# Streaming the first input and the first FFN weight parts in column pairs, with the opening norm's transposes, squares and warm-up matmuls re-timed

A Trainium2 kernel in Tile, reviewed for correctness before it was run.

## The reference

~~~python
import math
import jax, jax.numpy as jnp
from jax import lax
import numpy as np
D_MODEL = 1024
BATCH = 1
SEQ = 256
DEPTH = 2
N_A_LAYERS = DEPTH // 2
N_B_LAYERS = DEPTH - N_A_LAYERS
D_FF = 2816
A_HEADS = 8
A_KEY_DIM = 128
A_VAL_DIM = D_MODEL // A_HEADS
A_FORGET_DIM = A_HEADS * A_KEY_DIM
A_VAL_WIDTH = A_HEADS * A_VAL_DIM
A_IN_WIDTH = 2 * A_FORGET_DIM + 2 * A_VAL_WIDTH
A_CHUNK = 64
B_WINDOWS = (128, 512, 2048)
B_DILATIONS = (1, 4, 16)
B_GROUPS = 3
B_HEADS = 16
B_HEAD_DIM = D_MODEL // B_HEADS
B_QKV_WIDTH = B_GROUPS * B_HEADS * B_HEAD_DIM
B_BLOCK = 128
NUM_BUCKETS = 32
MAX_DISTANCE = 2048
EPS = 1e-6
kernel_name = 'yoco_hgrn2_dilated_macaron'
def _rms(x, gain):
    xf = x.astype(jnp.float32)
    y = xf * lax.rsqrt(jnp.mean(xf * xf, axis=-1, keepdims=True) + EPS)
    return (y * gain.astype(jnp.float32)).astype(x.dtype)
def _swiglu(h, w_in, w_out):
    gate, up = jnp.split(h @ w_in, 2, axis=-1)
    return (jax.nn.silu(gate) * up) @ w_out
def _lower_bounds(lb_logits):
    p = jax.nn.softmax(lb_logits.astype(jnp.float32), axis=0)
    return jnp.cumsum(p, axis=0)[:-1]
def _hgrn2(h, w_in, lb, out_gain, w_out):
    bsz, seq, _ = h.shape
    n_chunks = seq // A_CHUNK
    f32 = jnp.float32
    q, f, i, g = jnp.split(h @ w_in, [A_FORGET_DIM, 2 * A_FORGET_DIM, 2 * A_FORGET_DIM + A_VAL_WIDTH], axis=-1)
    log_f = jnp.logaddexp(jnp.log(lb), jnp.log1p(-lb) + jax.nn.log_sigmoid(f.astype(f32)))
    k = -jnp.expm1(log_f)
    q = jax.nn.silu(q.astype(f32))
    v = i.astype(f32)
    def to_chunks(t, dh):
        return t.reshape(bsz, n_chunks, A_CHUNK, A_HEADS, dh).transpose(1, 0, 3, 2, 4)
    qc, kc, gc = (to_chunks(t, A_KEY_DIM) for t in (q, k, log_f))
    vc = to_chunks(v, A_VAL_DIM)
    causal = jnp.tril(jnp.ones((A_CHUNK, A_CHUNK), dtype=bool))
    def step(state, inp):
        qb, kb, vb, gb = inp
        cum = jnp.cumsum(gb, axis=2)
        rel = cum[:, :, :, None, :] - cum[:, :, None, :, :]
        decay = jnp.exp(jnp.where(causal[:, :, None], rel, -jnp.inf))
        scores = jnp.einsum('bhtd,bhtsd,bhsd->bhts', qb, decay, kb)
        out = (jnp.einsum('bhts,bhse->bhte', scores, vb)
               + jnp.einsum('bhtd,bhde->bhte', qb * jnp.exp(cum), state))
        last = cum[:, :, -1, :]
        state = (jnp.exp(last)[..., None] * state
                 + jnp.einsum('bhsd,bhse->bhde', kb * jnp.exp(last[:, :, None, :] - cum), vb))
        return state, out
    state0 = jnp.zeros((bsz, A_HEADS, A_KEY_DIM, A_VAL_DIM), f32)
    _, o = lax.scan(step, state0, (qc, kc, vc, gc))
    o = o.transpose(1, 0, 3, 2, 4).reshape(bsz, seq, A_HEADS, A_VAL_DIM)
    o = _rms(o, out_gain) * jax.nn.silu(g.astype(f32)).reshape(bsz, seq, A_HEADS, A_VAL_DIM)
    return o.reshape(bsz, seq, A_VAL_WIDTH).astype(h.dtype) @ w_out
def _t5_bucket(dist):
    dist = np.asarray(dist, np.int32)
    max_exact = NUM_BUCKETS // 2
    large = max_exact + (np.log(np.maximum(dist, 1) / max_exact)
                         / math.log(MAX_DISTANCE / max_exact) * (NUM_BUCKETS - max_exact)).astype(np.int32)
    large = np.minimum(large, NUM_BUCKETS - 1)
    return np.where(dist < max_exact, dist, large).astype(np.int32)
def _band_static(window, dilation):
    nq = B_BLOCK // dilation
    wd = window // dilation
    nj = wd + nq
    m = np.arange(nj)[None, :] - np.arange(nq)[:, None]
    band = (m >= 0) & (m <= wd)
    bucket = _t5_bucket((wd - np.clip(m, 0, wd)) * dilation)
    return band, bucket
def _shared_kv(x, kv_norm, w_kv, k_gain):
    bsz, seq, _ = x.shape
    kv = (_rms(x, kv_norm) @ w_kv).reshape(bsz, seq, 2, B_GROUPS, B_HEADS, B_HEAD_DIM)
    k = _rms(kv[:, :, 0], k_gain[:, None, :])
    v = kv[:, :, 1]
    k_pads = [jnp.pad(k[:, :, g], ((0, 0), (w, 0), (0, 0), (0, 0))) for g, w in enumerate(B_WINDOWS)]
    v_pads = [jnp.pad(v[:, :, g], ((0, 0), (w, 0), (0, 0), (0, 0))) for g, w in enumerate(B_WINDOWS)]
    return k_pads, v_pads
def _dilated_attention(h, w_q, q_gain, w_o, k_pads, v_pads, rel_bias):
    bsz, seq, _ = h.shape
    n_blocks = seq // B_BLOCK
    f32 = jnp.float32
    q = (h @ w_q).reshape(bsz, seq, B_GROUPS, B_HEADS, B_HEAD_DIM)
    q = _rms(q, q_gain[:, None, :]) * (B_HEAD_DIM ** -0.5)
    q_groups = [q[:, :, g] for g in range(B_GROUPS)]
    statics = [_band_static(w, d) for w, d in zip(B_WINDOWS, B_DILATIONS)]
    biases = [rel_bias[bucket][..., g * B_HEADS:(g + 1) * B_HEADS].transpose(2, 0, 1).astype(f32)
              for g, (_, bucket) in enumerate(statics)]
    def block(b):
        start = b * B_BLOCK
        outs, lses = [], []
        for g, (window, dil) in enumerate(zip(B_WINDOWS, B_DILATIONS)):
            band = statics[g][0]
            nq = B_BLOCK // dil
            nj = window // dil + nq
            qb = lax.dynamic_slice_in_dim(q_groups[g], start, B_BLOCK, axis=1).reshape(bsz, nq, dil, B_HEADS, B_HEAD_DIM)
            kb = lax.dynamic_slice_in_dim(k_pads[g], start, window + B_BLOCK, axis=1).reshape(bsz, nj, dil, B_HEADS, B_HEAD_DIM)
            vb = lax.dynamic_slice_in_dim(v_pads[g], start, window + B_BLOCK, axis=1).reshape(bsz, nj, dil, B_HEADS, B_HEAD_DIM)
            s = jnp.einsum('birhd,bjrhd->bhrij', qb, kb).astype(f32) + biases[g][None, :, None]
            pos = start - window + jnp.arange(nj)[:, None] * dil + jnp.arange(dil)[None, :]
            valid = band[None, :, :] & (pos.T >= 0)[:, None, :]
            s = jnp.where(valid[None, None], s, -jnp.inf)
            lse = jax.nn.logsumexp(s, axis=-1)
            p = jnp.exp(s - lse[..., None]).astype(vb.dtype)
            o = jnp.einsum('bhrij,bjrhd->birhd', p, vb).reshape(bsz, B_BLOCK, B_HEADS, B_HEAD_DIM)
            outs.append(o.astype(f32))
            lses.append(lse.transpose(0, 3, 2, 1).reshape(bsz, B_BLOCK, B_HEADS))
        wts = jax.nn.softmax(jnp.stack(lses), axis=0)
        o = jnp.einsum('gbqh,gbqhd->bqhd', wts, jnp.stack(outs))
        return o.reshape(bsz, B_BLOCK, B_HEADS * B_HEAD_DIM).astype(h.dtype)
    o = lax.map(block, jnp.arange(n_blocks))
    o = o.transpose(1, 0, 2, 3).reshape(bsz, seq, B_HEADS * B_HEAD_DIM)
    return o @ w_o
def setup_inputs(seed: int = 0) -> dict:
    key = jax.random.key(seed)
    ks = jax.random.split(key, 16)
    def dense(k, shape, fan_in):
        return jax.random.normal(k, shape, jnp.float32) * fan_in ** -0.5
    def gain(k, shape):
        return 1.0 + 0.1 * jax.random.normal(k, shape, jnp.float32)
    return {
        'x': jax.random.normal(ks[0], (BATCH, SEQ, D_MODEL), jnp.float32),
        'norm_gain': gain(ks[1], (DEPTH, 3, D_MODEL)),
        'ffn_w_in': dense(ks[2], (DEPTH, 2, D_MODEL, 2 * D_FF), D_MODEL),
        'ffn_w_out': dense(ks[3], (DEPTH, 2, D_FF, D_MODEL), D_FF),
        'a_w_in': dense(ks[4], (N_A_LAYERS, D_MODEL, A_IN_WIDTH), D_MODEL),
        'a_lb_logits': 0.5 * jax.random.normal(ks[5], (N_A_LAYERS + 1, A_FORGET_DIM), jnp.float32),
        'a_out_gain': gain(ks[6], (N_A_LAYERS, A_VAL_DIM)),
        'a_w_out': dense(ks[7], (N_A_LAYERS, A_VAL_WIDTH, D_MODEL), A_VAL_WIDTH),
        'kv_norm': gain(ks[8], (D_MODEL,)),
        'w_kv': dense(ks[9], (D_MODEL, 2 * B_QKV_WIDTH), D_MODEL),
        'k_gain': gain(ks[10], (B_GROUPS, B_HEAD_DIM)),
        'b_w_q': dense(ks[11], (N_B_LAYERS, D_MODEL, B_QKV_WIDTH), D_MODEL),
        'b_q_gain': gain(ks[12], (N_B_LAYERS, B_GROUPS, B_HEAD_DIM)),
        'b_w_o': dense(ks[13], (N_B_LAYERS, B_HEADS * B_HEAD_DIM, D_MODEL), B_HEADS * B_HEAD_DIM),
        'rel_bias': 0.5 * jax.random.normal(ks[14], (NUM_BUCKETS, B_GROUPS * B_HEADS), jnp.float32),
    }
def reference(x, norm_gain, ffn_w_in, ffn_w_out, a_w_in, a_lb_logits, a_out_gain, a_w_out,
              kv_norm, w_kv, k_gain, b_w_q, b_q_gain, b_w_o, rel_bias):
    lower_bounds = _lower_bounds(a_lb_logits)
    k_pads, v_pads = None, None
    for layer in range(DEPTH):
        if layer == N_A_LAYERS:
            k_pads, v_pads = _shared_kv(x, kv_norm, w_kv, k_gain)
        x = x + 0.5 * _swiglu(_rms(x, norm_gain[layer, 0]), ffn_w_in[layer, 0], ffn_w_out[layer, 0])
        h = _rms(x, norm_gain[layer, 1])
        if layer < N_A_LAYERS:
            x = x + _hgrn2(h, a_w_in[layer], lower_bounds[layer], a_out_gain[layer], a_w_out[layer])
        else:
            j = layer - N_A_LAYERS
            x = x + _dilated_attention(h, b_w_q[j], b_q_gain[j], b_w_o[j], k_pads, v_pads, rel_bias)
        x = x + 0.5 * _swiglu(_rms(x, norm_gain[layer, 2]), ffn_w_in[layer, 1], ffn_w_out[layer, 1])
    return x
_drawn_inputs = setup_inputs
def setup_inputs(seed=0):
    import zlib
    import numpy as np
    out = dict(_drawn_inputs(seed))
    spreads = {}
    factors = {'kv_norm': 2.856, 'k_gain': 3.849, 'b_q_gain': 4.094}
    for name, (base, spread) in spreads.items():
        noise = np.random.default_rng([zlib.crc32(name.encode()), seed]).standard_normal(out[name].shape)
        drawn = base * np.exp(spread * noise) if base else spread * noise
        out[name] = __import__('jax').numpy.asarray(drawn.astype(out[name].dtype))
    for name, factor in factors.items():
        out[name] = (out[name] * factor).astype(out[name].dtype)
    return out
~~~

## The kernel before

This version passed the check below.

Parts that the change does not touch are left out, as marked.

~~~python
import math
from contextlib import ExitStack
import numpy as np
import concourse.bass as bass
import concourse.tile as tile
from concourse import mybir
from concourse._compat import with_exitstack
F32 = mybir.dt.float32
F32R = mybir.dt.float32r
I32 = mybir.dt.int32
AF = mybir.ActivationFunctionType
ALU = mybir.AluOpType
AX = mybir.AxisListType
PSUM = bass.MemoryType.PSUM
DRAM = bass.MemoryType.DRAM
P = 128
S = 256
NT = S // P
D = 1024
KD = D // P
DFF = 2816
FC = DFF // 256
KF = DFF // P
NK = 2
AH = 8
NG = 3
BH = 16
HD = 64
NB = 32
EPS = 1e-6
MASKED = -(2.0**100)
WINDOWS = (128, 512, 2048)
DILATIONS = (1, 4, 16)
MAX_DISTANCE = 2048
BIAS_AT = (0, 512, 640)
BIAS_LEN = (512, 128, 128)
BT = 768
SCW = S + P
ROW_LAG = 2
LB_LAG = 20
SC_BUFS = 3
WARM = 8
DIAG_LAG = 4
FEED_LAG = 1
GATE_LAG = 3
KEEP_LAG = 12
SUM_LAG = 5
SQ0 = 2
NORM_LAG = 6
SCALE_LAG = 3
LEVEL_LAG = 3
UNIT_LAG0 = 3
UNIT_LAG = 2
SCORE_LAG = 5
VALUE_LAG = 1
BLK = 32
QUADS = (2, 8)
def _constants():
    dist = np.arange(S)
    half = NB // 2
    large = half + (
# ... lines 62 to 65 left out
    for g, (w, dil) in enumerate(zip(WINDOWS, DILATIONS)):
        for j in range(BIAS_LEN[g]):
            d = 255 - j if g == 0 else 4 * (63 - j)
            if 0 <= d <= w and d % dil == 0:
                onehot[bucket[d], BIAS_AT[g] + j] = 1.0
            else:
                onehot[NB, BIAS_AT[g] + j] = MASKED
    s = np.arange(P)[:, None] % BLK
    masks = [s == np.arange(BLK)[None, :], s == 2 * np.arange(BLK // 2)[None, :]]
    for b in QUADS:
        c = np.arange(BLK // 2)[None, :]
        same = s // (4 * b) == c // (2 * b)
        at = c // b % 2
# ... lines 79 to 83 left out
def trunk(ctx, tc, x_in, norm_gain, ffn_w_in, ffn_w_out, a_w_in, a_lb_logits, a_out_gain, a_w_out,
          kv_norm, w_kv, k_gain, b_w_q, b_q_gain, b_w_o, rel_bias, c_onehot, c_masks, c_eye, out):
    nc = tc.nc
    NOSYNC = mybir.DependencyInfo(mybir.DependencyClass.NoSync, mybir.DependencyReason.DATA)
    const = ctx.enter_context(tc.tile_pool(name="const", bufs=1))
    wraw = ctx.enter_context(tc.tile_pool(name="wraw", bufs=4))
    wsp = ctx.enter_context(tc.tile_pool(name="wsp", bufs=6))
    act = ctx.enter_context(tc.tile_pool(name="act", bufs=1))
    tmp = ctx.enter_context(tc.tile_pool(name="tmp", bufs=1))
    tmp4 = ctx.enter_context(tc.tile_pool(name="tmp4", bufs=4))
    small = ctx.enter_context(tc.tile_pool(name="small", bufs=4))
    psa = ctx.enter_context(tc.tile_pool(name="psa", bufs=4, space=PSUM))
    psm = ctx.enter_context(tc.tile_pool(name="psm", bufs=4, space=PSUM))
    def bank(name):
        return psm.tile([P, 512], F32, tag="m", name=name)
    def reverse(ap):
        step, n = ap.ap[-1]
        return bass.AP(tensor=ap.tensor, offset=ap.offset + step * (n - 1), ap=[*ap.ap[:-1], [-step, n]])
    def rows_of(v, r):
        return v.rearrange("(i r) d -> r i d", r=4)[r]
    def keep_order(first, then):
        tc.add_manual_dep(then.ins, first.ins.name, NOSYNC, reason="one accumulation group at a time in a bank")
    xT = act.tile([P, KD, S], F32, tag="res", name="res")
    first = ctx.enter_context(ExitStack())
    early = first.enter_context(tc.tile_pool(name="early", bufs=1))
    x = early.tile([P, NT, D], F32, name="x")
    ident = const.tile([P, P], F32, name="ident")
    grow = early.tile([48, P], F32, name="grow")
    for t in range(NT):
        nc.sync.dma_start(x[:, t, 0:512], x_in[t * P : (t + 1) * P, 0:512])
    nc.scalar.dma_start(ident, c_eye)
    nc.scalar.dma_start(grow, norm_gain.rearrange("l n (k p) -> (l n k) p", p=P))
    warm = early.tile([P, 512], mybir.dt.bfloat16, name="warm")
    nc.vector.memset(warm, 0.0)
    wps = bank("wps")
    for i in range(WARM):
        nc.tensor.matmul(wps, warm[:, :P], warm, start=True, stop=True)
    gT = const.tile([P, 56], F32, name="gT")
    mhalf = const.tile([P, 8], F32, name="mhalf")
    nc.gpsimd.memset(mhalf, -0.5)
    silu = early.tile([P, 8], F32, name="silu")
    nc.scalar.activation(silu, mhalf, AF.Silu)
    ones = const.tile([P, 8], F32, name="ones")
    nc.gpsimd.memset(ones, 1.0)
    def gain_of(layer, n):
        i = (layer * 3 + n) * KD
        return gT[:, i : i + KD]
    kv_gain = gT[:, 48:56]
    def gains(row, c):
# ... lines 133 to 136 left out
    pending = []
    def defer(lag, fn):
        pending.append([lag, fn])
    def run_one():
        job = min(pending, key=lambda j: j[0])
        pending.remove(job)
        job[1]()
# ... lines 144 to 152 left out
    class Halves:
        def __init__(self, pool, nk, tag):
            self.hl = pool.tile([P, nk, 2, S], F32R, tag=tag, name=tag)
            self.h, self.l = self.hl[:, :, 0, :], self.hl[:, :, 1, :]
            self.made = [0] * nk
        def put(self, ks, tokens, src, view=None):
            h, l = (view(v) if view else v[:, ks, tokens] for v in (self.h, self.l))
            nc.scalar.copy(h, src)
            nc.vector.tensor_tensor(l, src, h.bitcast(F32), op=ALU.subtract)
# ... lines 162 to 165 left out
            nc.scalar.activation(h, src, AF.Copy, scale=scale)
            nc.vector.scalar_tensor_tensor(l, src, scale, h.bitcast(F32), op0=ALU.mult, op1=ALU.subtract)
            self.made[k] += (tokens.stop - tokens.start) // P
        def need(self, k):
            while self.made[k] < NT:
                run_one()
    after_load = []
    def load_part(pieces, nk):
        raw = wraw.tile([P, NK, 512], F32, tag="raw", name="raw")
        for c0, src in pieces:
            nc.sync.dma_start(raw[:, :nk, c0 : c0 + src.shape[-1]], src)
        if after_load:
            after_load.pop()()
        wh = wsp.tile([P, NK, 512], F32R, tag="wh", name="wh")
        wl = wsp.tile([P, NK, 512], F32R, tag="wl", name="wl")
        nc.scalar.copy(wh[:, :nk, :], raw[:, :nk, :])
        nc.vector.tensor_tensor(wl[:, :nk, :], raw[:, :nk, :], wh[:, :nk, :].bitcast(F32), op=ALU.subtract)
        return wh, wl
    def accumulators():
        return [psa.tile([P, 512], F32, tag="acc", name=f"acc{t}") for t in range(NT)]
    def linear(xs, nkt, columns, consume):
        ps = accumulators()
        for k0 in range(0, nkt, NK):
            nk = min(NK, nkt - k0)
            wh, wl = load_part([(c0, v[:, k0 : k0 + nk, :]) for c0, v in columns], nk)
            for k in range(nk):
                xs.need(k0 + k)
            for t in range(NT):
                tok = slice(t * P, (t + 1) * P)
                for k in range(nk):
                    kk = k0 + k
                    nc.tensor.matmul(ps[t], xs.h[:, kk, tok], wh[:, k, :], start=kk == 0, stop=False)
                    nc.tensor.matmul(ps[t], xs.h[:, kk, tok], wl[:, k, :], start=False, stop=False)
                    nc.tensor.matmul(ps[t], xs.l[:, kk, tok], wh[:, k, :], start=False, stop=kk == nkt - 1)
                if k0 + nk == nkt:
                    consume(t, ps[t])
                tick()
    def products_T(xs, ps, k0, nk, nkt, wh, wl, consume, off=0):
        for k in range(nk):
            xs.need(k0 + k)
        for i, acc in enumerate(ps):
            opening = None
            for c in range(2):
                w = slice((2 * i + c) * P, (2 * i + c + 1) * P)
                to = acc[:, c * S : (c + 1) * S]
                for k in range(nk):
                    kk = k0 + k
                    mm = nc.tensor.matmul(to, wh[:, off + k, w], xs.h[:, kk, :], start=kk == c == 0, stop=False)
                    if kk == 0 and c == 0:
                        opening = mm
                    elif kk == 0:
                        keep_order(opening, mm)
                    nc.tensor.matmul(to, wh[:, off + k, w], xs.l[:, kk, :], start=False, stop=False)
                    nc.tensor.matmul(
                        to, wl[:, off + k, w], xs.h[:, kk, :], start=False, stop=kk == nkt - 1 and c == 1
                    )
            if k0 + nk == nkt:
                consume(i, acc.rearrange("p (c t) -> p c t", c=2))
            tick()
    def linear_T(norm, columns, spans, consume):
        xs = norm.sets[0][1]
        parts = [load_part([(c0, v[:, k0 : k0 + NK, :]) for c0, v in columns], NK) for k0 in range(0, KD, NK)]
        for i, n in [(i, n) for i in range(len(spans)) for n in range(len(parts))]:
            if n == 0:
                ps = accumulators()
            wh, wl = parts[n]
            for k in range(NK):
                xs.need(n * NK + k)
            for c, acc in zip(spans[i], ps):
                for k in range(NK):
                    kk = n * NK + k
                    w = slice(c, c + P)
                    def low():
                        nc.tensor.matmul(acc[:, 0:S], wl[:, k, w], xs.h[:, kk, :], start=False, stop=False)
                    if kk > 0:
                        low()
                    nc.tensor.matmul(
# ... lines 243 to 245 left out
                        start=kk == 0,
                        stop=kk == KD - 1,
                    )
                    if kk == 0:
                        low()
            if n + 1 == len(parts):
                norm.with_rows(lambda i=i, ps=ps: consume(i, ps))
            tick()
    def total(acc, pool, tag):
        y = pool.tile([P, S], F32, tag=tag, name=tag)
# ... lines 256 to 258 left out
    class Norm:
        def __init__(self, sets, by_token=True):
            self.spreads = by_token
            self.sets = [(g, Halves(act, KD, tag)) for g, tag in sets]
            self.fed = 0
            self.r = None
            self.by_token = None
            self.waiting = []
        def rows(self, k):
            tp = bank("tp")
            for c in range(2):
                for t in range(NT):
                    at = c * S + t * P
                    nc.tensor.transpose(tp[:, at : at + P], x[:, t, (k + c) * P : (k + c + 1) * P], ident)
            return tp.rearrange("p (c t) -> p c t", c=2)
        def feed_rows(self, k, tp):
            for g, halves in self.sets:
                for c in range(2):
                    halves.put_scaled(k + c, slice(0, S), tp[:, c, :], g[:, k + c : k + c + 1])
            def keep():
                nc.vector.tensor_copy(xT[:, k : k + 2, :], tp)
            defer(KEEP_LAG, keep)
        def square_rows(self, n, t):
            if self.fed == 0:
                self.ssq = small.tile([P, NT, 2], F32, tag="ssq", name="ssq")
            junk = tmp4.tile([P, 512], F32, tag="s5", name="junk")
# ... lines 285 to 287 left out
            if self.fed == 2 * NT:
                tot = small.tile([P, NT], F32, tag="tot", name="tot")
                nc.vector.tensor_tensor(tot, self.ssq[:, :, 0], self.ssq[:, :, 1], op=ALU.add)
                self.finish(tot)
        def feed(self, k):
            for g, halves in self.sets:
                for kk in range(k, k + 2):
                    halves.put_scaled(kk, slice(0, S), xT[:, kk, :], g[:, kk : kk + 1])
            defer(1, lambda: self.square(k))
        def square(self, k):
            xs = xT[:, k : k + 2, :]
            if self.fed == 0:
                self.sum = sq = tmp.tile([P, 2, S], F32, tag="sum", name="sum")
            else:
                sq = tmp4.tile([P, 2, S], F32, tag="s5", name="sqx")
# ... lines 303 to 305 left out
            self.fed += 2
            if self.fed == KD:
                nc.vector.tensor_tensor(self.sum[:, 0, :], self.sum[:, 0, :], self.sum[:, 1, :], op=ALU.add)
                defer(SUM_LAG, self.sums)
        def sums(self):
            tp = bank("ssq")
            for t in range(NT):
                nc.tensor.matmul(
                    tp[:, t : t + 1], self.sum[:, 0, t * P : (t + 1) * P], ones[:, 0:1], start=True, stop=True
                )
            self.finish(tp[:, :NT])
        def finish(self, total):
            tot = small.tile([P, NT], F32, tag="tot", name="tot")
            nc.vector.tensor_scalar(tot, total, 1.0 / D, EPS, op0=ALU.mult, op1=ALU.add)
            self.e = small.tile([P, NT], F32, tag="eps", name="eps")
            nc.vector.tensor_scalar(self.e, tot, EPS, None, op0=ALU.mult)
            self.r = small.tile([P, NT], F32, tag="rstd", name="rstd")
            nc.gpsimd.tensor_tensor(self.r, tot, mhalf[:, :NT], op=ALU.pow)
            if self.spreads:
                defer(ROW_LAG, self.spread)
        def spread(self):
            rp = bank("rp")
            for t in range(NT):
                nc.tensor.transpose(rp[:, t * P : (t + 1) * P], self.rstd(t).broadcast_to([P, P]), ident)
            self.half = small.tile([P, NT], F32, tag="half", name="half")
            nc.vector.tensor_scalar(self.half, self.r, 0.5, None, op0=ALU.mult)
            self.by_token = tmp.tile([P, S], F32, tag="row", name="row")
            nc.scalar.copy(self.by_token, rp[:, :S])
            self.half_row = tmp.tile([P, S], F32, tag="hrow", name="hrow")
# ... lines 335 to 337 left out
        def with_rows(self, fn):
            if self.by_token is None:
                self.waiting.append(fn)
            else:
                fn()
        def rstd(self, t):
# ... lines 344 to 346 left out
    def rstd_of(ssq, n, count, eps=EPS):
        v = small.tile([P, 8], F32, tag="var", name="var")
        nc.vector.tensor_scalar(v[:, :n], ssq, 1.0 / count, eps, op0=ALU.mult, op1=ALU.add)
        r = small.tile([P, 8], F32, tag="rs8", name="rs8")
        nc.gpsimd.tensor_tensor(r[:, :n], v[:, :n], mhalf[:, :n], op=ALU.pow)
        return r
    def add_to_x(n, i, ps, norm, row=None, old=None):
        k = 4 * n + 2 * i
        if row is not None:
            y = tmp4.tile([P, 2, S], F32, tag="s5", name="ysc")
            nc.vector.tensor_tensor(y, ps, row.unsqueeze(1).broadcast_to([P, 2, S]), op=ALU.mult)
            ps = y
        to = xT[:, k : k + 2, :]
        if old is None:
            nc.vector.tensor_tensor(to, ps, to, op=ALU.add)
        else:
            nc.vector.tensor_tensor(*old(k, to, ps), op=ALU.add)
        defer(FEED_LAG, lambda: norm.feed(k))
    def half_of(w, n):
        return w.rearrange("(k p) n -> p k n", p=P)[:, :, n * 512 : (n + 1) * 512]
    def out_projection(xs, w, norm, old=None):
        ps = [accumulators() for n in range(2)]
        def part(n, k):
            return load_part([(0, half_of(w, n)[:, k : k + NK, :])], NK)
        def done(n):
            return lambda i, acc: add_to_x(n, i, acc, norm, old=old)
        for n in range(2):
            for k in range(0, KD - NK, NK):
                products_T(xs, ps[n], k, NK, KD, *part(n, k), done(n))
        last = [part(n, KD - NK) for n in range(2)]
        for n in range(2):
            for k in range(NK):
                products_T(xs, ps[n], KD - NK + k, 1, KD, *last[n], done(n), off=k)
    def ffn(layer, f, norm, following):
        with tc.tile_pool(name=f"ff{layer}{f}", bufs=1) as pool, tc.tile_pool(name=f"fg{layer}{f}", bufs=2) as pool2:
            ffn_within(pool, pool2, layer, f, norm, following)
    def ffn_within(pool, pool2, layer, f, norm, following):
        w_in = ffn_w_in[layer, f].rearrange("(k p) n -> p k n", p=P)
        hidden = Halves(pool, KF, "hid")
        for c in range(FC):
            def consume(i, ps, c=c):
                g = total(ps[0], pool2, "g")
                u = total(ps[1], pool2, "u")
                nc.gpsimd.tensor_tensor(g, g, norm.by_token, op=ALU.mult)
                nc.scalar.activation(g, g, AF.Silu)
                nc.gpsimd.tensor_tensor(u, u, g, op=ALU.mult)
                k = 2 * c + i
                hidden.put(slice(k, k + 1), slice(0, S), u.unsqueeze(1))
            a, b = c * 256, DFF + c * 256
            linear_T(
                norm,
                [(0, w_in[:, :, a : a + 256]), (256, w_in[:, :, b : b + 256])],
                [(0, 256), (P, 256 + P)],
                consume,
            )
        w_out = ffn_w_out[layer, f]
        if following is not None:
            for n in range(2):
                ps = accumulators()
                for k in range(0, KF, NK):
                    products_T(
                        hidden,
                        ps,
                        k,
                        NK,
                        KF,
                        *load_part([(0, half_of(w_out, n)[:, k : k + NK, :])], NK),
                        lambda i, acc, n=n: add_to_x(n, i, acc, following, row=norm.half_row),
                    )
            return
# ... lines 417 to 421 left out
        def put_out(t, n, ps):
            xv = xn[:, t, n * 512 : (n + 1) * 512]
            nc.vector.scalar_tensor_tensor(xv, ps, norm.half[:, t : t + 1], xv, op0=ALU.mult, op1=ALU.add)
            for r in range(2):
                nc.sync.dma_start(
                    rows_of(out, 2 * t + r)[:, n * 512 : (n + 1) * 512], xv[64 * r : 64 * r + 64, :]
                )
        xn = pool.tile([P, NT, D], F32, name="xn")
        for n in range(2):
            for t in range(NT):
                defer(1 + 4 * (2 * n + t), lambda t=t, n=n: to_rows(t, n))
        for n in range(2):
            linear(hidden, KF, [(0, half_of(w_out, n))], lambda t, ps, n=n: put_out(t, n, ps))
    norm = Norm([(gain_of(0, 0), "xT")])
    tps = [norm.rows(k) for k in (0, 2)]
    gains(grow, 0)
    for k in (0, 2):
        norm.feed_rows(k, tps[k // 2])
    def second_half():
        for t in range(NT):
            nc.sync.dma_start(x[:, t, 512:1024], x_in[t * P : (t + 1) * P, 512:1024])
        for k in (4, 6):
            defer(1, lambda k=k: norm.feed_rows(k, norm.rows(k)))
        for n in range(2):
            for t in range(NT):
                defer(SQ0 + n, lambda n=n, t=t: norm.square_rows(n, t))
    lrow = early.tile([16, P], F32, name="lrow")
    nc.scalar.dma_start(lrow, a_lb_logits.rearrange("l (h d) -> (l h) d", d=P))
    kvrow = early.tile([KD, P], F32, name="kvrow")
    nc.scalar.dma_start(kvrow, kv_norm.rearrange("(k p) -> k p", p=P))
    lb = const.tile([P, 8], F32, name="lb")
    omlb = const.tile([P, 8], F32, name="omlb")
    def lower_bounds():
        lps = bank("lps")
        nc.tensor.transpose(lps[:, :16], lrow, ident[:16, :16])
        lT = early.tile([P, 16], F32, name="lT")
        nc.vector.tensor_copy(lT, lps[:, :16])
        lmax = early.tile([P, 8], F32, name="lmax")
        nc.vector.tensor_tensor(lmax, lT[:, 0:8], lT[:, 8:16], op=ALU.max)
        lexp = early.tile([P, 16], F32, name="lexp")
        for i in range(2):
            nc.vector.tensor_tensor(lexp[:, 8 * i : 8 * i + 8], lT[:, 8 * i : 8 * i + 8], lmax, op=ALU.subtract)
        nc.scalar.activation(lexp, lexp, AF.Exp)
        lsum = early.tile([P, 8], F32, name="lsum")
        nc.vector.tensor_tensor(lsum, lexp[:, 0:8], lexp[:, 8:16], op=ALU.add)
        nc.vector.reciprocal(lsum, lsum)
        nc.vector.tensor_tensor(lb, lexp[:, 0:8], lsum, op=ALU.mult)
        nc.vector.tensor_scalar(omlb, lb, -1.0, 1.0, op0=ALU.mult, op1=ALU.add)
    defer(LB_LAG, lower_bounds)
    defer(LB_LAG, lambda: gains(kvrow, 48))
    after_load.append(second_half)
    norm2 = Norm([(gain_of(0, 1), "xT")])
    ffn(0, 0, norm, norm2)
    first.close()
    with ExitStack() as hgrn:
        hp = hgrn.enter_context(tc.tile_pool(name="hgrn", bufs=1))
        hp2 = hgrn.enter_context(tc.tile_pool(name="hgr2", bufs=2))
        masks = hp.tile([P, BLK + BLK // 2 + len(QUADS) * 3 * BLK // 2], I32, name="masks")
        nc.scalar.dma_start(masks, c_masks)
        og = hp.tile([P, P], F32, name="og")
        nc.scalar.dma_start(og, a_out_gain[0:1, :].broadcast_to([P, P]))
        w_in = a_w_in[0].rearrange("(k p) n -> p k n", p=P)
        xs = norm2.sets[0][1]
        fg = [hp.tile([P, 4, S], F32, name=f"fg{a}") for a in range(2)]
        qz = [hp.tile([P, 2, 4, S], F32, name=f"qz{a}") for a in range(2)]
        kd = [hp.tile([P, 4, S], F32, name=f"kd{a}") for a in range(2)]
        qd = [z[:, 1] for z in qz]
        stc = [hp.tile([P, 8, BLK], F32, name=f"stc{a}") for a in range(2)]
        st = [hp.tile([P, 8, P], F32, name=f"st{a}") for a in range(2)]
        sx = [hp.tile([P, 4, P], F32, name=f"sx{a}") for a in range(2)]
        vv = hp.tile([P, NT, D], F32, name="vv")
        oo = hp.tile([P, NT, D], F32, name="oo")
        for a in range(2):
            nc.gpsimd.memset(st[a], 0.0)
            nc.gpsimd.memset(stc[a], 0.0)
        def columns(which, a):
            c = which * D + a * 512
            return [(0, w_in[:, :, c : c + 512])]
        def scaled_sum(acc):
            y = total(acc, hp2, "g")
            nc.gpsimd.tensor_tensor(y, y, norm2.by_token, op=ALU.mult)
            return y
        def forget(a):
            def consume(i, ps):
                for j, acc in enumerate(ps):
                    h = 2 * i + j
# ... lines 508 to 513 left out
                    nc.gpsimd.tensor_scalar(kd[a][:, h, :], fg[a][:, h, :], -1.0, 1.0, op0=ALU.mult, op1=ALU.add)
            return consume
        def query(a):
            def consume(i, ps):
                for j, acc in enumerate(ps):
                    h = 2 * i + j
# ... lines 520 to 522 left out
                if i == 1:
                    defer(DIAG_LAG, lambda: diagonal(a))
            return consume
        def in_blocks(a, sp, width, qs):
            for i in range(8):
                for g in range(P // BLK):
                    tok = slice((i % 2) * P + g * BLK, (i % 2) * P + (g + 1) * BLK)
                    rhs = qs(i // 2, tok)
                    to = sp[g * BLK : (g + 1) * BLK, i * width : (i + 1) * width]
                    if len(rhs.shape) == 3:
                        to = to.rearrange("p (n b) -> p n b", b=rhs.shape[-1])
                    nc.tensor.matmul(to, kd[a][:, i // 2, tok], rhs, start=True, stop=True)
        def merge(a, c, b, to, src):
            m = masks[:, c : c + BLK // 2].rearrange("p (o n b) -> p o n b", o=1, b=b)
            nc.vector.copy_predicated(to, m.broadcast_to([P, 8, BLK // 2 // b, b]), src)
        def decayed(a, b, dec):
# ... lines 539 to 548 left out
            if b == 64:
                return None
            nd = hp2.tile([P, 512], F32, tag="dec", name="dec")
            nc.vector.tensor_tensor(nd[:, :nb], dv[:, :, 0], dv[:, :, 1], op=ALU.mult)
            return nd[:, :nb]
        def diagonal(a):
            sp = bank("spd")
            in_blocks(a, sp, 2 * BLK, lambda h, tok: qz[a][:, :, h, tok])
            nd = decayed(a, 1, fg[a].rearrange("p h t -> p (h t)"))
            later = past(a, QUADS[0], nd)
            defer(LEVEL_LAG, lambda: quads(a, 0, nd, later))
            sv = sp.rearrange("p (i z c) -> p z i c", z=2, c=BLK)
            nc.vector.copy_predicated(
# ... lines 562 to 567 left out
        def past(a, b, dec):
            w = hp.tile([P, 3, 512], F32, tag="past", name="past")
# ... lines 570 to 582 left out
        def quads(a, i, dec, w):
# ... lines 584 to 597 left out
            nd = hp2.tile([P, 512], F32, tag="dec", name="dec")
# ... lines 599 to 606 left out
            nd = ends[:, 0]
            if i + 1 < len(QUADS):
                later = past(a, QUADS[i + 1], nd)
                defer(LEVEL_LAG, lambda: quads(a, i + 1, nd, later))
            else:
                defer(LEVEL_LAG, lambda: between(a, BLK, nd))
            sv = sp[:, : 8 * 3 * BLK // 2].rearrange("p (i z c) -> p z i c", i=8, z=3)
            for z, w_b in enumerate((2 * b, 2 * b, b)):
                to = stc[a].rearrange("p i (n two b) -> p i n two b", two=2, b=w_b)[:, :, :, 1, :]
                c = BLK + (1 + 3 * i + z) * (BLK // 2)
                merge(a, c, w_b, to, sv[:, z].rearrange("p i (n b) -> p i n b", b=w_b))
            if i + 1 == len(QUADS):
                for g in range(P // BLK):
                    blk = slice(g * BLK, (g + 1) * BLK)
                    nc.scalar.copy(st[a][blk, :, blk], stc[a][blk, :, :])
        def between(a, b, dec):
            sp = bank("spb")
            firsts = range(0, P, 2 * b)
            for i in range(8):
                for s in firsts:
                    at = (i % 2) * P + s
                    nc.tensor.matmul(
                        sp[s : s + b, i * b : (i + 1) * b],
                        kd[a][:, i // 2, at : at + b],
                        qd[a][:, i // 2, at + b : at + 2 * b],
                        start=True,
                        stop=True,
                    )
            nd = decayed(a, b, dec)
            if nd is not None:
                defer(LEVEL_LAG, lambda: between(a, 2 * b, nd))
            else:
                defer(LEVEL_LAG, lambda: halves_apart(a))
            for s in firsts:
                nc.scalar.copy(
# ... lines 642 to 644 left out
        def halves_apart(a):
            sp = bank("spx")
            for h in range(4):
                nc.tensor.matmul(
                    sp[:, h * P : (h + 1) * P], kd[a][:, h, 0:P], qd[a][:, h, P : 2 * P], start=True, stop=True
                )
            nc.scalar.copy(sx[a], sp.rearrange("p (h c) -> p h c", c=P))
            scored[a] = True
            values(a)
        def value(a):
            def consume(t, ps):
                nc.scalar.activation(vv[:, t, a * 512 : (a + 1) * 512], ps, AF.Copy, scale=norm2.rstd(t))
                if t == NT - 1:
                    valued[a] = True
                    values(a)
            return consume
        def values(a):
            if scored[a] and valued[a]:
                for t in range(NT):
                    defer(1, lambda t=t: attended(a, t))
        def attended(a, t):
            ob = bank("ob")
            before = None
            for h in range(4):
                c = (4 * a + h) * P
                terms = [(st[a][:, 2 * h + t, :], vv[:, t, c : c + P])]
                if t == 1:
                    terms.append((sx[a][:, h, :], vv[:, 0, c : c + P]))
                for i, (lhsT, rhs) in enumerate(terms):
                    mm = nc.tensor.matmul(
                        ob[:, h * P : (h + 1) * P], lhsT, rhs, start=i == 0, stop=i == len(terms) - 1
                    )
                    if before is not None:
                        keep_order(before, mm)
                    before = mm
            sq = tmp4.tile([P, 512], F32, tag="s5", name="osq")
            nc.scalar.activation(sq, ob, AF.Square)
            ss = small.tile([P, 8], F32, tag="ss8", name="oss")
            nc.vector.tensor_reduce(ss[:, :4], sq.rearrange("p (h c) -> p h c", c=P), axis=AX.X, op=ALU.add)
            rs = rstd_of(ss[:, :4], 4, P)
            for h in range(4):
                nc.vector.tensor_scalar(
                    oo[:, t, (4 * a + h) * P : (4 * a + h + 1) * P],
                    ob[:, h * P : (h + 1) * P],
                    rs[:, h : h + 1],
                    None,
                    op0=ALU.mult,
                )
        def gate(a):
            def transposed(t, on):
                tp = bank("tpo")
                for h in range(4):
                    nc.tensor.transpose(tp[:, h * P : (h + 1) * P], on[:, h * P : (h + 1) * P], ident)
                heads = slice(4 * a, 4 * a + 4)
                oT.put(
                    heads,
                    slice(t * P, (t + 1) * P),
                    tp.rearrange("p (h i r) -> p h i r", h=4, r=4),
                    lambda v: v[:, heads, :].rearrange("p k (r i) -> p k i r", r=4)[:, :, 32 * t : 32 * t + 32, :],
                )
            def gated(t, sg):
                on = tmp4.tile([P, 512], F32, tag="s5", name="on")
                nc.vector.tensor_tensor(on, sg, oo[:, t, a * 512 : (a + 1) * 512], op=ALU.mult)
                defer(GATE_LAG, lambda: transposed(t, on))
            def consume(t, ps):
                sg = hp2.tile([P, 512], F32, tag="dec", name="slg")
                nc.scalar.activation(sg, ps, AF.Silu, scale=norm2.rstd(t))
                nc.vector.tensor_tensor(
                    sg.rearrange("p (h c) -> p h c", c=P),
# ... lines 714 to 716 left out
                )
                defer(1, lambda: gated(t, sg))
            return consume
        scored, valued = [False] * 2, [False] * 2
        oT = Halves(act, KD, "xK")
        linear_T(norm2, columns(1, 0), [(0, P), (2 * P, 3 * P)], forget(0))
        xo = hp.tile([P, KD, S], F32, name="xo")
        nc.gpsimd.tensor_copy(xo, xT)
        linear_T(norm2, columns(0, 0), [(0, P), (2 * P, 3 * P)], query(0))
        linear_T(norm2, columns(1, 1), [(0, P), (2 * P, 3 * P)], forget(1))
        linear_T(norm2, columns(0, 1), [(0, P), (2 * P, 3 * P)], query(1))
        for a in range(2):
            linear(xs, KD, columns(2, a), value(a))
        for a in range(2):
            linear(xs, KD, columns(3, a), gate(a))
# ... lines 732 to 741 left out
    with ExitStack() as attn:
        ap_ = attn.enter_context(tc.tile_pool(name="attn", bufs=1))
        dp = attn.enter_context(tc.tile_pool(name="attd", bufs=1, space=DRAM))
        btd = dp.tile([BH, BT], F32, name="btd")
        qkT = ap_.tile([P, NG], F32, name="qkT")
        with tc.tile_pool(name="attb", bufs=1) as bp_:
            rel = bp_.tile([NB + 1, NG * BH], F32, name="rel")
            nc.gpsimd.memset(rel, 1.0)
            nc.scalar.dma_start(rel[0:NB, :], rel_bias)
            onehot = bp_.tile([NB + 1, BT], F32, name="onehot")
            nc.scalar.dma_start(onehot, c_onehot)
            bt = bp_.tile([BH, BT], F32, name="bt")
# ... lines 754 to 761 left out
            qg = bp_.tile([NG, 2, HD], F32, name="qg")
            kg = bp_.tile([NG, 2, HD], F32, name="kg")
# ... lines 764 to 766 left out
            qk = bp_.tile([NG, P], F32, name="qk")
# ... lines 768 to 773 left out
        q0 = ap_.tile([P, BH, S], F32R, name="q0")
        qT = ap_.tile([P, NG - 1, BH // 2, S], F32, name="qT")
        def places(c):
            return slice(64 * c, 64 * c + 64), slice(64 - 64 * c, 128 - 64 * c)
        def normed(ps, nh, mean, then):
            sq = tmp4.tile([P, 512], F32, tag="s5", name="sqh")
            nc.scalar.activation(sq[:, : nh * HD], ps, AF.Square)
            ss = small.tile([P, 8], F32, tag="ss8", name="ssh")
# ... lines 782 to 801 left out
        def query2(g, a):
            def consume(t, ps):
                tok = slice(t * P, (t + 1) * P)
                def put(tp):
# ... lines 806 to 826 left out
        kvp = attn.enter_context(tc.tile_pool(name="kv", bufs=2))
        scp = attn.enter_context(tc.tile_pool(name="sc", bufs=SC_BUFS))
        ptp = attn.enter_context(tc.tile_pool(name="pt", bufs=4))
        class Quarter:
            def __init__(self, j):
                self.j = j
                self.kh = kvp.tile([P, 4, S], F32R, tag="kh", name="kh")
                self.kl = kvp.tile([P, 4, S], F32R, tag="kl", name="kl")
                self.kT = kvp.tile([P, NG - 1, 2, S], F32, tag="kT", name="kT")
                self.vt = kvp.tile([P, NT, 256], F32, tag="vt", name="vt")
                self.vn = kvp.tile([P, 4, 256], F32, tag="vn", name="vn")
# ... lines 838 to 840 left out
            def blocks(self, pieces):
                def consume(t, ps):
                    keys, nk, c = [], 0, 0
                    for kind, g0, g1, p0, p1 in pieces:
# ... lines 845 to 864 left out
            def put_keys(self, t, g, p0, p1, tp):
# ... lines 866 to 869 left out
                for c in range(2):
# ... lines 871 to 875 left out
                    nc.scalar.copy(l[other], l[own].bitcast(F32))
            def put_values(self, t, g, c0, c1, ps):
                r = norm2.rstd(t)
                if g == 0:
# ... lines 880 to 905 left out
            def scores(self, hh, t):
                h = 4 * self.j + hh
                rows = slice(HD * (h % 2), HD * (h % 2) + HD)
                if t == 0:
                    self.bias = kvp.tile([P, 258], F32, tag="bias", name="bias")
                    self.near = kvp.tile([P, 2, 64], F32, tag="near", name="near")
# ... lines 912 to 921 left out
                sc = scp.tile([P, SCW], F32, tag="sc", name="sc")
                negm = small.tile([P, 2], F32, tag="negm", name="negm")
# ... lines 924 to 956 left out
                z = small.tile([P, 2], F32, tag="z", name="z")
# ... lines 958 to 961 left out
            def transposed(self, hh, t, scf):
                if t == 0:
                    self.pT[hh] = ptp.tile([P, 3, NT, P], F32, tag="pT", name="pT")
# ... lines 965 to 1005 left out
_INS = [
# ... lines 1007 to 1009 left out
def kernel(**inputs):
# ... lines 1011 to 1017 left out
    for name, a in given.items():
        arrays[f"in_{name}_dram"] = a
        args.append(
            nc.dram_tensor(f"in_{name}_dram", a.shape, mybir.dt.from_np(a.dtype), kind="ExternalInput").ap()
        )
    args.append(nc.dram_tensor("out_dram", (S, D), F32, kind="ExternalOutput").ap())
# ... lines 1024 to 1028 left out
~~~

## The change

The start-up is reorganised so that TensorE begins real work after a quarter of x has arrived. x is fetched in four 256-column pieces, the later three queued behind successive weight parts. The first `linear_T` goes part by part over both spans, and a `rows_first` hook transposes and scales the next pair of x column blocks as each part is loaded. Extra warm-up matmuls cover the early wait, the squares for the norm are spread over later ticks, and the small `lrow` and `kvrow` loads move off the critical start.

~~~diff
--- before.py
+++ after.py
@@ -39,14 +39,16 @@
 ROW_LAG = 2
 LB_LAG = 20
 SC_BUFS = 3
 WARM = 8
+WARM_ON = 10
 DIAG_LAG = 4
 FEED_LAG = 1
 GATE_LAG = 3
 KEEP_LAG = 12
 SUM_LAG = 5
 SQ0 = 2
+SQ_STEP = 2
 NORM_LAG = 6
 SCALE_LAG = 3
 LEVEL_LAG = 3
 UNIT_LAG0 = 3
@@ -108,17 +110,21 @@
     early = first.enter_context(tc.tile_pool(name="early", bufs=1))
     x = early.tile([P, NT, D], F32, name="x")
     ident = const.tile([P, P], F32, name="ident")
     grow = early.tile([48, P], F32, name="grow")
-    for t in range(NT):
-        nc.sync.dma_start(x[:, t, 0:512], x_in[t * P : (t + 1) * P, 0:512])
+    def load_x(k):
+        cols = slice(k * P, (k + 2) * P)
+        nc.sync.dma_start(x[:, :, cols], x_in.rearrange("(t p) d -> p t d", p=P)[:, :, cols])
+    load_x(0)
     nc.scalar.dma_start(ident, c_eye)
     nc.scalar.dma_start(grow, norm_gain.rearrange("l n (k p) -> (l n k) p", p=P))
     warm = early.tile([P, 512], mybir.dt.bfloat16, name="warm")
     nc.vector.memset(warm, 0.0)
     wps = bank("wps")
-    for i in range(WARM):
-        nc.tensor.matmul(wps, warm[:, :P], warm, start=True, stop=True)
+    def keep_warm(n):
+        for i in range(n):
+            nc.tensor.matmul(wps, warm[:, :P], warm, start=True, stop=True)
+    keep_warm(WARM)
     gT = const.tile([P, 56], F32, name="gT")
     mhalf = const.tile([P, 8], F32, name="mhalf")
     nc.gpsimd.memset(mhalf, -0.5)
     silu = early.tile([P, 8], F32, name="silu")
@@ -174,9 +180,9 @@
         raw = wraw.tile([P, NK, 512], F32, tag="raw", name="raw")
         for c0, src in pieces:
             nc.sync.dma_start(raw[:, :nk, c0 : c0 + src.shape[-1]], src)
         if after_load:
-            after_load.pop()()
+            after_load.pop(0)()
         wh = wsp.tile([P, NK, 512], F32R, tag="wh", name="wh")
         wl = wsp.tile([P, NK, 512], F32R, tag="wl", name="wl")
         nc.scalar.copy(wh[:, :nk, :], raw[:, :nk, :])
         nc.vector.tensor_tensor(wl[:, :nk, :], raw[:, :nk, :], wh[:, :nk, :].bitcast(F32), op=ALU.subtract)
@@ -221,14 +227,27 @@
                     )
             if k0 + nk == nkt:
                 consume(i, acc.rearrange("p (c t) -> p c t", c=2))
             tick()
-    def linear_T(norm, columns, spans, consume):
+    def linear_T(norm, columns, spans, consume, part_first=None):
         xs = norm.sets[0][1]
-        parts = [load_part([(c0, v[:, k0 : k0 + NK, :]) for c0, v in columns], NK) for k0 in range(0, KD, NK)]
-        for i, n in [(i, n) for i in range(len(spans)) for n in range(len(parts))]:
+        def load(k0):
+            return load_part([(c0, v[:, k0 : k0 + NK, :]) for c0, v in columns], NK)
+        starts = range(0, KD, NK)
+        if part_first is None:
+            parts = [load(k0) for k0 in starts]
+            turns = [(i, n) for i in range(len(spans)) for n in range(len(starts))]
+        else:
+            parts = []
+            turns = [(i, n) for n in range(len(starts)) for i in range(len(spans))]
+        banks = {}
+        for i, n in turns:
+            if n == len(parts):
+                parts.append(load(starts[n]))
+                part_first(n)
             if n == 0:
-                ps = accumulators()
+                banks[i] = accumulators()
+            ps = banks[i]
             wh, wl = parts[n]
             for k in range(NK):
                 xs.need(n * NK + k)
             for c, acc in zip(spans[i], ps):
@@ -376,12 +395,12 @@
         last = [part(n, KD - NK) for n in range(2)]
         for n in range(2):
             for k in range(NK):
                 products_T(xs, ps[n], KD - NK + k, 1, KD, *last[n], done(n), off=k)
-    def ffn(layer, f, norm, following):
+    def ffn(layer, f, norm, following, part_first=None):
         with tc.tile_pool(name=f"ff{layer}{f}", bufs=1) as pool, tc.tile_pool(name=f"fg{layer}{f}", bufs=2) as pool2:
-            ffn_within(pool, pool2, layer, f, norm, following)
-    def ffn_within(pool, pool2, layer, f, norm, following):
+            ffn_within(pool, pool2, layer, f, norm, following, part_first)
+    def ffn_within(pool, pool2, layer, f, norm, following, part_first):
         w_in = ffn_w_in[layer, f].rearrange("(k p) n -> p k n", p=P)
         hidden = Halves(pool, KF, "hid")
         for c in range(FC):
             def consume(i, ps, c=c):
@@ -397,8 +416,9 @@
                 norm,
                 [(0, w_in[:, :, a : a + 256]), (256, w_in[:, :, b : b + 256])],
                 [(0, 256), (P, 256 + P)],
                 consume,
+                part_first if c == 0 else None,
             )
         w_out = ffn_w_out[layer, f]
         if following is not None:
             for n in range(2):
@@ -432,24 +452,29 @@
                 defer(1 + 4 * (2 * n + t), lambda t=t, n=n: to_rows(t, n))
         for n in range(2):
             linear(hidden, KF, [(0, half_of(w_out, n))], lambda t, ps, n=n: put_out(t, n, ps))
     norm = Norm([(gain_of(0, 0), "xT")])
-    tps = [norm.rows(k) for k in (0, 2)]
     gains(grow, 0)
-    for k in (0, 2):
-        norm.feed_rows(k, tps[k // 2])
-    def second_half():
-        for t in range(NT):
-            nc.sync.dma_start(x[:, t, 512:1024], x_in[t * P : (t + 1) * P, 512:1024])
-        for k in (4, 6):
-            defer(1, lambda k=k: norm.feed_rows(k, norm.rows(k)))
-        for n in range(2):
-            for t in range(NT):
-                defer(SQ0 + n, lambda n=n, t=t: norm.square_rows(n, t))
+    norm.feed_rows(0, norm.rows(0))
     lrow = early.tile([16, P], F32, name="lrow")
-    nc.scalar.dma_start(lrow, a_lb_logits.rearrange("l (h d) -> (l h) d", d=P))
     kvrow = early.tile([KD, P], F32, name="kvrow")
-    nc.scalar.dma_start(kvrow, kv_norm.rearrange("(k p) -> k p", p=P))
+    def rows_first(n):
+        if n == 0:
+            for m in range(2):
+                for t in range(NT):
+                    defer(SQ0 + SQ_STEP * m, lambda m=m, t=t: norm.square_rows(m, t))
+        k = 2 * n + 2
+        if k < KD:
+            tp = norm.rows(k)
+            norm.feed_rows(k, tp)
+        if n == 0:
+            keep_warm(WARM_ON)
+    def small_rows():
+        nc.scalar.dma_start(lrow, a_lb_logits.rearrange("l (h d) -> (l h) d", d=P))
+        nc.scalar.dma_start(kvrow, kv_norm.rearrange("(k p) -> k p", p=P))
+    for k in range(2, KD, 2):
+        after_load.append(lambda k=k: load_x(k))
+    defer(LB_LAG - 8, small_rows)
     lb = const.tile([P, 8], F32, name="lb")
     omlb = const.tile([P, 8], F32, name="omlb")
     def lower_bounds():
         lps = bank("lps")
@@ -468,11 +493,10 @@
         nc.vector.tensor_tensor(lb, lexp[:, 0:8], lsum, op=ALU.mult)
         nc.vector.tensor_scalar(omlb, lb, -1.0, 1.0, op0=ALU.mult, op1=ALU.add)
     defer(LB_LAG, lower_bounds)
     defer(LB_LAG, lambda: gains(kvrow, 48))
-    after_load.append(second_half)
     norm2 = Norm([(gain_of(0, 1), "xT")])
-    ffn(0, 0, norm, norm2)
+    ffn(0, 0, norm, norm2, rows_first)
     first.close()
     with ExitStack() as hgrn:
         hp = hgrn.enter_context(tc.tile_pool(name="hgrn", bufs=1))
         hp2 = hgrn.enter_context(tc.tile_pool(name="hgr2", bufs=2))
~~~

## The check

The check is the build for the chip, then a run in the instruction-level simulator with its race detector on. The run must end, and the outputs must be finite and agree with the reference within bounds. The ways it can end:

A. it passes
B. a data race: two accesses to the same memory (SBUF, PSUM or DRAM) that nothing orders, a PSUM bank conflict among them
C. a semaphore race: a wait that different increments can meet, or an increment or clear that is not ordered with a wait and can change what the wait sees
D. deadlock or hang: instructions wait on each other for ever, whether the build finds the cycle, the simulator stops, or the run times out
E. NaN or inf turns up in an output or on the way
F. wrong values: finite, but they differ from the reference by more than the check allows
G. a read of memory that was never written or still holds another tile's data, or an access out of bounds
H. the build refuses the kernel: no space, an operand or instruction that the hardware rules do not allow, or a check of the builder such as low-precision accumulation
I. the chip stops the program with an error

## The review, before the run

**Order of the first `linear_T`.** With `part_first`, the (part, span) turns are (0,0) (0,1) (1,0) (1,1) (2,0) (2,1) (3,0) (3,1), each ending in `tick()`. A part is loaded at its first turn. Each of the first three loads pops one entry of `after_load`:
- part 0 issues `load_x(2)`
- part 1 issues `load_x(4)`
- part 2 issues `load_x(6)`

So x columns 768:1024 get their DMA only in turn 5, after four ticks.

**Transposes of x (safe).** `rows_first(n)` reads block pair k = 2n+2 straight after the load that issued it. `norm.rows(0)` follows `load_x(0)`. `xs.need(2n)` and `xs.need(2n+1)` are already satisfied, so `run_one` is not forced.

**Squares of x (least trust).** `rows_first(0)` runs in turn 1, before its tick. It queues `defer(SQ0 + SQ_STEP * m, ...)`, so lag 2 for m=0 and lag 4 for m=1. `square_rows(m, t)` works on 512-column halves, as `ssq` being `[P, NT, 2]` and `self.fed == 2 * NT` show.
- m=0 reads columns 0:512. Both loads were issued in or before turn 1, so this is safe.
- m=1 reads columns 512:1024. If a lag-4 job runs at the fourth tick, it is emitted after turn (1,1). By then `load_x(4)` has been issued but `load_x(6)` has not.

Tile derives dependencies from the order in which the code traces accesses. The square therefore gets no read-after-write edge on the later DMA. The DMA instead gets a write-after-read edge and waits for the square. ScalarE would then read 256 never-written columns for each token tile.

The old code had no such problem: `second_half` issued both DMAs before queueing the squares. The body of `tick` is not shown. Only if a lag of 4 means the fifth tick does the read fall after turn (2,0) and become safe. No visible line enforces the order, and the margin is at best one turn.

**PSUM tag "m", four slots (safe).** `wps` now lives until `keep_warm(WARM_ON)`. Up to there the holders are `wps`, any bank that `gains` uses, tp0 and tp2. tp4 can take a slot released by `gains`, and tp6 the slot of `wps`. The four tp tiles stay held for `keep`, and `rp` needs a fifth bank. `keep` needs only its own tp and `xT`, so it can be scheduled ahead; the old version had the same pressure.

**PSUM tag "acc", four slots (safe).** `banks` holds two accumulators for each of two spans, exactly four. The next chunk waits for `consume`, which waits for `spread`, as before. Each accumulator uses one group in its own bank. `start=kk == 0` precedes the first `low()`, and since each accumulator has its own bank, interleaving spans does not clear another group's bits.

**Weight slots (safe).** The four parts of the first chunk fit the six slots of `wh` and `wl`, and `raw` rotates through four.

**Small rows (safe).** `small_rows` has lag 12, `lower_bounds` and `gains(kvrow, 48)` lag 20. All run within the first FFN, before `first.close()`. `run_one` takes the smallest lag, so their order holds.

**Closures and indices (safe).** `k=k`, `m=m, t=t` and `i=i, ps=ps` are bound. `after_load.pop(0)` gives 2, 4, 6. `rows_first(3)` computes k=8 and skips. The DMA view `"(t p) d -> p t d"` matches `x[:, :, cols]`.

**Numerics.** Apart from the doubtful read, the same products accumulate in the same order within each bank.

Chances: A 36, B 2, C 1, D 4, E 14, F 2, G 39, H 2, I 0.

Forecast: G

## The result

The version read memory that it had not written, or went out of bounds.

~~~text
RuntimeError: Attempt to read data for sbuf tensor x_86 (id: 7) accessed memory that's partially uninitialized
~~~

## The repair

A later version passed the same check. Against the failing version:

~~~diff
--- before.py
+++ after.py
@@ -41,19 +41,19 @@
 SC_BUFS = 3
 WARM = 8
 WARM_ON = 10
 DIAG_LAG = 4
 FEED_LAG = 1
 GATE_LAG = 3
 KEEP_LAG = 12
 SUM_LAG = 5
 SQ0 = 2
-SQ_STEP = 2
+SQ_STEP = 3
 NORM_LAG = 6
 SCALE_LAG = 3
 LEVEL_LAG = 3
 UNIT_LAG0 = 3
 UNIT_LAG = 2
 SCORE_LAG = 5
 VALUE_LAG = 1
 BLK = 32
 QUADS = (2, 8)
@@ -261,19 +261,19 @@
                     nc.tensor.matmul(
                         acc,
                         wh[:, k, w],
                         xs.hl[:, kk, :, :].rearrange("p a t -> p (a t)"),
                         start=kk == 0,
                         stop=kk == KD - 1,
                     )
                     if kk == 0:
                         low()
-            if n + 1 == len(parts):
+            if n + 1 == len(starts):
                 norm.with_rows(lambda i=i, ps=ps: consume(i, ps))
             tick()
     def total(acc, pool, tag):
         y = pool.tile([P, S], F32, tag=tag, name=tag)
         nc.scalar.copy(y, acc[:, S : 2 * S])
         nc.vector.tensor_tensor(y, acc[:, 0:S], y, op=ALU.add)
         return y
     class Norm:
         def __init__(self, sets, by_token=True):
~~~

## Which parts matter

Each of these was run through the same check:

- only the part of the repair at lines 270 to 270 (from `if n + 1 == len(parts):`) of the failing version: read memory that it had not written, or went out of bounds, as before

## Why

The message names `x_86`, which is the tile from `x = early.tile([P, NT, D], F32, name="x")`. It is read by the transposes in `rows` and by `square_rows`. The fault is that the squares of the second half of the columns are emitted before the last quarter of `x` has been loaded.

**Loads.** In the first `linear_T` the turns are (part, span) = (0,0), (0,1), (1,0), (1,1), (2,0), (2,1), (3,0), (3,1). Each ends in `tick()`. A part is loaded at its first turn, and `after_load.pop(0)()` then issues one piece of `x`:
- `load_x(2)` in turn (0,0)
- `load_x(4)` in turn (1,0)
- `load_x(6)` in turn (2,0), the fifth turn

**Squares.** `rows_first(0)` runs in turn (0,0), before that turn's tick. It queues `defer(SQ0 + SQ_STEP * m, ...)`, so m=1 gets a lag of 2 + 2 = 4. A lag of 4 counted in ticks comes due at the fourth tick, after turn (1,1). Only `load_x(0)`, `load_x(2)` and `load_x(4)` stand before that point.

The m=1 square covers columns 512:1024. Columns 512:768 have been loaded and 768:1024 have not, which fits "partially uninitialized". No earlier write of those bytes exists, so the read gets no dependency on a write. The later DMA is instead ordered behind the read, and timing cannot rescue it.

The transposes are not the reader. `rows(6)` is called by `rows_first(2)`, right after the load that issues `load_x(6)`. `square_rows(0, t)` reads only columns 0:512, already issued.

**The repair.** `SQ_STEP = 3` makes the lag 5. The square then comes due at the fifth tick, after turn (2,0), where `load_x(6)` has been issued. The read gets its dependency, so this is a cure and does not merely silence the check. The order still rests on a tick count with no spare turn.

The run of line 270 alone failed as before, so that line does not remove this fault and the `SQ_STEP` line is needed. `SQ_STEP` alone was not run.

**Line 270** repairs a separate mistake. With `part_first`, `parts` grows one entry at a time, so `if n + 1 == len(parts):` is true in all eight turns. `consume` is then handed over eight times for the first chunk, not twice, and six of these come before the last part. By reading, the last call for each span follows its complete accumulation and overwrites `hidden`; the extra calls work on partial sums. Whether they would fail the check on their own is not shown.

The body of `tick` is left out, and so are the lines of `square_rows` that read `x`; the columns of each square are inferred from the shape of `ssq` and the old `SQ0 + n` halves. That a lag of 4 falls before `load_x(6)` is inferred from the message, and the passing lag of 5 agrees with it.

## On a chip

It would do harm: by the code, the square of columns 768:1024 runs before the DMA that fills them, so `ssq`, and from it the norm's `self.r`, would be built from whatever bytes SBUF held. The transposed `x` itself would still be right. This rests on the code's order alone and was not run on a chip.

## The review in hindsight

The review named the cause and chose the right letter. The deciding step was "By then `load_x(4)` has been issued but `load_x(6)` has not", reached by listing the eight turns, placing each `load_x` in its turn and setting the lag of 4 against the ticks. It also saw that the DMA would be ordered after the read.

One real flaw remains. Under "PSUM tag "acc"" it says "The next chunk waits for `consume`, which waits for `spread`, as before", taking for granted that `consume` is still reached once per span. The unchanged line `if n + 1 == len(parts):` was printed, and with `part_first` the change turned `parts` from a full list into a growing one. Putting n = 0 and one entry into that test gives true in the very first turn. That was not the fault the check reported, but the review missed it and the later version mends it.

## What to carry to other kernels

When one load is split into pieces issued over several loop turns, list for every reader, including deferred ones, which pieces stand before it in code order. A read traced before its write gets no dependency on it, so a lag counted in ticks must be checked against the turn that issues the last piece. When a list that was complete before a loop becomes one that grows inside it, look again at every use of its length, including lines the change does not touch.
